# A change to a kernel

A Trainium2 kernel in Tile. Each change is traced through the code before it is run; then its result is given, and at the end why.

## The inputs

From the reference program:

~~~python
D_MODEL = 2048
BATCH = 1
SEQ = 256
DEPTH = 1
HEAD_DIM = 128
BRANCH_WIDTH = D_MODEL // 2
N_BRANCH = 3
PLE_DIM = 256
NORM_EPS = 1e-6
LRU_BLOCK = 64
LRU_BLOCKS = BRANCH_WIDTH // LRU_BLOCK
CONV_WIDTH = 4
LRU_C = 8.0
NSA_HEADS = BRANCH_WIDTH // HEAD_DIM
NSA_KV_HEADS = 2
NSA_GROUP = NSA_HEADS // NSA_KV_HEADS
NSA_KV_WIDTH = NSA_KV_HEADS * HEAD_DIM
CMP_BLOCK = 32
CMP_STRIDE = 16
CMP_HIDDEN = 256
SEL_BLOCK = 64
SEL_TOPK = 16
WINDOW = 512
NSA_Q_BLOCK = 32
FOX_HEADS = BRANCH_WIDTH // HEAD_DIM
FOX_Q_BLOCK = 128
FORGET_BIAS = 3.0
N_IN = sum(size for _, size in IN_SPLITS)
kernel_name = 'hybrid_rglru_nsa_fox_block'
~~~

The reference program's inputs, by name, type and shape:

~~~text
x: float32 [1, 256, 2048]
p: float32 [1, 1, 256, 256]
ln_gain: float32 [1, 2048]
w_in: float32 [1, 2048, 15904]
b_in: float32 [1, 15904]
conv_w: float32 [1, 4, 1024]
conv_b: float32 [1, 1024]
lru_wa: float32 [1, 16, 64, 64]
lru_ba: float32 [1, 1024]
lru_wx: float32 [1, 16, 64, 64]
lru_bx: float32 [1, 1024]
lru_lambda: float32 [1, 1024]
cmp_w1: float32 [1, 2, 4096, 256]
cmp_w2: float32 [1, 2, 256, 128]
cmp_pos: float32 [1, 2, 32, 128]
nsa_q_gain: float32 [1, 128]
nsa_k_gain: float32 [1, 128]
fox_q_gain: float32 [1, 128]
fox_k_gain: float32 [1, 128]
w_branch: float32 [1, 3, 1024, 2048]
w_out: float32 [1, 2048, 2048]
w_ple: float32 [1, 256, 2048]
ple_gain: float32 [1, 2048]
w_ple_gate: float32 [1, 2048, 2048]
~~~

## The kernel

This version passes the check below. Parts that the changes do not touch are left out, as marked.

~~~python
from collections import deque
from contextlib import ExitStack
import numpy as np
import concourse.bass as bass
import concourse.tile as tile
from concourse import mybir
from concourse._compat import with_exitstack
F32 = mybir.dt.float32
R32 = mybir.dt.float32r
AF = mybir.ActivationFunctionType
OP = mybir.AluOpType
AX = mybir.AxisListType
P = 128
D = 2048
S = 256
# ... lines 16 to 25 left out
KT = D // P
# ... lines 27 to 36 left out
for _name, _n in (("ln_gain", 16), ("conv_w", 32), ("conv_b", 8), ("ba", 8), ("bx", 8), ("lam", 8),
                  ("nq", 1), ("nk", 1), ("fq", 1), ("fk", 1), ("pos", 64), ("lru_x", 8), ("cmp", 4),
                  ("lru_gate", 8), ("nsa_gate", 8), ("fox_gate", 8), ("merge", 48), ("ple", 16)):
# ... lines 40 to 48 left out
NSA = [f"nsa{g}{p}{t}" for g in range(2) for p in range(2) for t in range(2)]
ROWS = [
    ("kk", 0, [("k_slc", 0, 256), ("k_win", 0, 256)]),
# ... lines 52 to 55 left out
] + [(nm, c, [(nm, 512 * c, 512)]) for c in range(2) for nm in ("fox_q", "fox_k", "fox_v")]
def segments(cols):
    return [(OFF[nm] + a, n) for nm, a, n in cols]
def plan():
    def item(kind, key, ks, n, src, rows=2, needs=(), starts=(), **more):
        return [dict(kind=kind, key=key, k=i, nk=rows, n=n, src=src, first=i == 0, last=i + rows == ks,
# ... lines 62 to 96 stand in the diff
        out += item("gate", (c0, n), KT, n, ("w_ple_gate", None, [(c0, n)]), rows=1024 // n,
                    needs=lambda k: (f"ht{k // 4}",))
    at = 0
    for h in out:
        h["off"] = at
        at += h["nk"] * P * h["n"]
    return out, at
class Clock:
    def __init__(self):
        self.t = {"pe": 0.0, "v": 0.0, "a": 0.0, "g": 0.0, "d": 0.0}
        self.uses = {}
        self.tables = None
    def add(self, which, cost, out, ins, late=0.0):
        start = self.t[which]
        regions = [(out, True)] + [(x, False) for x in ins]
        spans = []
        for ap, writes in regions:
            free = list(ap.ap)[1:]
            lo = ap.offset
            hi = lo + sum(s * (n - 1) for s, n in free)
            name = ap.tensor.name
            spans.append((name, lo, hi, writes))
            for l, h, t, w, e in self.uses.get(name, ()):
                if (writes or w) and l <= hi and lo <= h:
                    start = max(start, t + (0.0 if e == which else 60.0))
        if which == "pe" and start > self.t["pe"] + 100: PRED.append((round(self.t["pe"]), round(start - self.t["pe"]), out.tensor.name))
        end = start + cost
        self.t[which] = end
        low = min(self.t[x] for x in ("pe", "v", "a"))
        for name, lo, hi, writes in spans:
            kept = [u for u in self.uses.get(name, ()) if u[2] > low and not (u[0] >= lo and u[1] <= hi and writes)]
            self.uses[name] = kept + [(lo, hi, end + late, writes, which)]
# ... lines 129 to 132 left out
class Metered:
    def __init__(self, eng, clock, which):
        self.eng, self.clock, self.which = eng, clock, which
    def __getattr__(self, name):
        call, clock, which = getattr(self.eng, name), self.clock, self.which
        def run(out, *args, **kw):
# ... lines 139 to 143 left out
            if name == "dma_start":
                clock.add("d", n * out.shape[0] * 4 / 331.0, out, [], 2000.0)
                return r
            if which == "pe":
                moving = args[1] if name == "matmul" else out
                parts = 1 if moving.dtype == R32 else 2
                cost = parts * max(50.0, n * (1 if name == "transpose" else parts) / 2.4 + 2.5)
            elif which == "a":
                func = args[1]
                tables = {AF.Sigmoid: 1, AF.Sqrt: 2, AF.Exp: 3}.get(func, clock.tables)
                if func == AF.Tanh and clock.tables == 2:
                    tables = 3
                cost = 140.0 + 0.833 * n + (1300.0 if tables != clock.tables else 0.0)
                clock.tables = tables
# ... lines 158 to 160 left out
                cost = 1000.0
            clock.add(which, cost, out, ins)
# ... lines 163 to 169 stand in the diff
        self.most = most
        self.clock = clock
# ... lines 172 to 177 stand in the diff
        self.urgent.append((name, gen))
    def tick(self, hurry=False):
        while len(self.active) < self.most and self.pending:
            self.active.append(self.pending.popleft())
        for group in (self.urgent, self.active):
            for task in list(group):
                if self.clock.behind() > self.slack and not hurry:
                    return
                try:
                    if next(task[1]) and group is self.active:
                        group.remove(task)
# ... lines 189 to 194 stand in the diff
    def take(self, n=1):
        while True:
            ready = [x for x in self.free if x[1] <= self.clock.t["pe"]]
# ... lines 198 to 202 left out
    def back(self, *banks):
        self.free += [(b, self.clock.done()) for b in banks]
    def settle(self):
        t = self.clock.done()
# ... lines 207 to 212 stand in the diff
@with_exitstack
def block_kernel(ctx: ExitStack, tc: tile.TileContext, io):
    nc = tc.nc
    clock = Clock()
    V, A, T, G, Q = (Metered(e, clock, n) for e, n in ((nc.vector, "v"), (nc.scalar, "a"), (nc.tensor, "pe"),
                                                      (nc.gpsimd, "g"), (nc.sync, "d")))
    pool = lambda name, bufs=1, **k: ctx.enter_context(tc.tile_pool(name=name, bufs=bufs, **k))
    cp = pool("cp")
# ... lines 221 to 228 stand in the diff
    ctx.enter_context(tc.manual_schedule())
    uid = [0]
    def nm(s):
        uid[0] += 1
        return f"{s}_{uid[0]}"
    def big(shape, dt=F32, name="b8"):
        return k8.tile(shape, dt, tag="k8", name=nm("k8_" + name))
    def mid(shape, dt=F32, name="b4"):
        return k4.tile(shape, dt, tag="k4", name=nm("k4_" + name))
    def two(shape, dt=F32, name="b2"):
        return k2.tile(shape, dt, tag="k2", name=nm("k2_" + name))
    def one(shape, dt=F32, name="b1"):
        return k1.tile(shape, dt, tag="k1", name=nm("k1_" + name))
    def sml(shape, dt=F32, name="s"):
        return sp.tile(shape, dt, tag="sp", name=nm("sp_" + name))
    def f(ap):
# ... lines 245 to 251 stand in the diff
            V.tensor_tensor(lo, src, f(hi), op=OP.subtract)
        else:
            A.activation(hi, src, AF.Copy, scale=scale)
# ... lines 255 to 262 left out
    for h in halves:
        h["cost"] = h["nk"] * h["n"] * (0.85 if h["kind"] == "cmp" else 2.56)
    def issue(h, k=0, nk=None):
        m, n = h["nk"] * h["n"], h["n"]
        nk = nk or h["nk"]
        if k == 0:
            h["raw"] = wp.tile([P, 1024], F32, tag="raw", bufs=RAW, name=nm("raw"))
        Q.dma_start(h["raw"][:, k * n:(k + nk) * n],
                    bass.AP(tensor=wsrc.tensor, offset=wsrc.offset + h["off"] + k * n, ap=[[m, P], [1, nk * n]]))
    def cut(h, k=0, nk=None):
        m, n = h["nk"] * h["n"], h["n"]
        nk = nk or h["nk"]
        if k == 0:
            h["whl"] = [wp.tile([P, 1024], R32, tag=x, bufs=AHEAD + 1, name=nm(x)) for x in ("wh", "wl")]
        wh, wl = h["whl"]
        ks = slice(k * n, (k + nk) * n)
# ... lines 279 to 282 left out
    def by_rows(h, x):
        if h["first"]:
            turn[0] ^= 1
        n = h["n"]
        out = [mains[2 * turn[0] + t][:, :n] for t in range(NT)]
# ... lines 288 to 293 stand in the diff
        return out
    def by_cols(h, x):
        if h["first"]:
            turn[0] ^= 1
        nct = h["n"] // P
        out = [mains[2 * turn[0] + c // 2][:, (c % 2) * S:(c % 2 + 1) * S] for c in range(nct)]
# ... lines 300 to 305 stand in the diff
        return out
    def banks_of(h):
        nct = h["n"] // P
        return [(mains[2 * turn[0] + q][:, :min(2, nct - 2 * q) * S], 2 * q, min(2, nct - 2 * q))
                for q in range((nct + 1) // 2)]
    def halves_of(pairs_):
        return lambda k: (pairs_[k // 8][0][:, k % 8, :], pairs_[k // 8][1][:, k % 8, :])
    st = {}
    xT = [big([P, 8, S], name="xT") for _ in range(2)]
    cst = cp.tile([P, N_CST], F32, name="cst")
    vec = cp.tile([P, N_VEC], F32, name="vec")
    def x_pair(i):
        return xT[i // 4][:, 2 * (i % 4):2 * (i % 4) + 2, :]
    A.dma_start(vec, io["vec"])
# ... lines 320 to 325 left out
    A.dma_start(cst, io["cst"])
# ... lines 327 to 330 left out
    def vcol(name, i=0):
        return vec[:, VEC[name] + i:VEC[name] + i + 1]
    e_dram = dp.tile([P, KT, S], F32, name="e_dram")
# ... lines 334 to 338 left out
    for _ in range(WARM):
        T.matmul(banks[0][:, :P], ones, ones, start=True, stop=True)
    def rsqrt(out, ss, n):
        V.tensor_scalar(out, ss, 1.0 / n, EPS, op0=OP.mult, op1=OP.add)
        rows, m = out.shape[0], out.shape[1]
        G.tensor_tensor(out, out, half_n[:rows, :m], op=OP.pow)
    def softplus(out, x, n):
        a, b, c, d = (sml([P, n], name="spl") for _ in range(4))
        V.scalar_tensor_tensor(a, x, -1.0, x, op0=OP.mult, op1=OP.max)
        A.activation(a, a, AF.Exp, scale=-1.0)
        V.tensor_scalar(b, a, 2.0, None, op0=OP.add)
        V.reciprocal(b, b)
        V.tensor_tensor(a, a, b, op=OP.mult)
        V.tensor_tensor(b, a, a, op=OP.mult)
# ... lines 353 to 355 left out
        V.scalar_tensor_tensor(c, c, 1.0, a, op0=OP.add, op1=OP.mult)
        V.tensor_scalar(d, x, 0.0, None, op0=OP.max)
        V.scalar_tensor_tensor(out, c, 2.0, d, op0=OP.mult, op1=OP.add)
    def squares(x, acc, first):
        if first:
            A.activation(acc, x, AF.Square)
        else:
            sq = two([P, 2, S], name="sq")
            A.activation(sq, x, AF.Square)
            V.tensor_tensor(acc, acc, sq, op=OP.add)
    def row_scales(name, acc):
        b, = yield from side.take()
        for t in range(NT):
            for i in range(2):
                T.matmul(banks[b][:, 2 * t:2 * t + 2], acc[:, i, t * P:(t + 1) * P], ones[:, :2],
                         start=i == 0, stop=i == 1)
        yield True
        r = sml([P, 4], name="rsc")
        rsqrt(r, banks[b][:, :4], D)
# ... lines 375 to 383 stand in the diff
        st[name] = out
    hn = [(big([P, 8, S], R32, name="hnh"), big([P, 8, S], R32, name="hnl")) for _ in range(2)]
    spc = cp.tile([P, 8], F32, name="spc")
    spn = cp.tile([P, 8], F32, name="spn")
    gqn = cp.tile([P, 1], F32, name="gqn")
    gqf = cp.tile([P, 1], F32, name="gqf")
    bg = cp.tile([P, NT, 24], F32, name="bg")
    ff = cp.tile([P, NT, 8], F32, name="ff")
    cq = cp.tile([P, NT, 8], F32, name="cq")
    vch, vcl = (cp.tile([NCMP, 2, P], R32, name=n) for n in ("vch", "vcl"))
    xacc = two([P, 2, S], name="xacc")
    def hn_first(i, ks=range(2)):
        hi, lo = (t[:, 2 * (i % 4):2 * (i % 4) + 2, :] for t in hn[i // 4])
        for k in ks:
            split(hi[:, k, :], lo[:, k, :], x_pair(i)[:, k, :], vcol("ln_gain", 2 * i + k))
    def hn_scale(i):
        for k in range(2):
            x = x_pair(i)[:, k, :]
            V.scalar_tensor_tensor(x, x, vcol("ln_gain", 2 * i + k), st["rs"], op0=OP.mult, op1=OP.mult)
    def hn_again(i):
        split(*(t[:, 2 * (i % 4):2 * (i % 4) + 2, :] for t in hn[i // 4]), x_pair(i))
    def vec_task():
# ... lines 406 to 411 left out
        V.tensor_scalar(spc, spc, 8.0, None, op0=OP.mult)
        V.tensor_scalar(gqn, vcol("nq"), SCALE, None, op0=OP.mult)
        V.tensor_scalar(gqf, vcol("fq"), SCALE, None, op0=OP.mult)
# ... lines 415 to 441 stand in the diff
            t = one([P, S], name="th")
            x = dst[:, k0 + c, :]
            A.activation(t, ps, AF.Tanh, bias=hb, scale=0.5)
            A.activation(x, ps, AF.Identity, bias=hb, scale=0.5)
            V.scalar_tensor_tensor(x, t, 1.0, x, op0=OP.add, op1=OP.mult)
            if c % 2:
# ... lines 448 to 454 stand in the diff
        wd = mid([P, 2, 2, P], name="wd")
        G.dma_start(wd, io["wd"][:, 2 * i:2 * i + 2])
        for c in range(2):
            ct = 2 * i + c
            V.tensor_scalar(uc[:, c, :], u[:, ct, :], vcol("conv_w", 4 * ct + 3), vcol("conv_b", ct),
                            op0=OP.mult, op1=OP.add)
            for s in (1, 2, 3):
                V.scalar_tensor_tensor(uc[:, c, s:], u[:, ct, :S - s], vcol("conv_w", 4 * ct + 3 - s),
# ... lines 463 to 466 left out
        wds = mid([P, 2, 2, 2, P], R32, name="wds")
        wdh, wdl = wds[:, 0], wds[:, 1]
        split(wdh, wdl, wd)
        yield from side.settle()
        bs = yield from side.take(2)
        for c in range(2):
# ... lines 473 to 478 stand in the diff
            ct = 2 * i + c
            A.activation(rec[:, c, :], banks[bs[c]][:, :S], AF.Sigmoid, bias=vcol("ba", ct))
            A.activation(inp[:, c, :], banks[bs[c]][:, S:], AF.Sigmoid, bias=vcol("bx", ct))
        side.back(*bs)
        yield True
        for c in range(2):
            ct = 2 * i + c
            A.activation(th[:, c, :], rec[:, c, :], AF.Tanh, scale=spc[:, ct:ct + 1])
        for c in range(2):
            ct = 2 * i + c
            A.activation(rec[:, c, :], rec[:, c, :], AF.Exp, scale=spn[:, ct:ct + 1])
        V.tensor_tensor(inp, inp, uc, op=OP.mult)
        yield True
        A.activation(uc, rec, AF.Square)
        V.scalar_tensor_tensor(th, uc, 1.0, th, op0=OP.add, op1=OP.mult)
        yield True
        A.activation(th, th, AF.Sqrt)
        V.tensor_tensor(th, th, inp, op=OP.mult)
        yield True
# ... lines 498 to 503 stand in the diff
        for ap, c, m in banks:
            x = dst[:, c:c + m, :]
            V.tensor_tensor(x, ap.rearrange("p (a s) -> p a s", s=S),
                            st["rs"][:, None, :].to_broadcast([P, m, S]), op=OP.mult)
            for i in range(c, c + m):
                A.activation(dst[:, i, :], dst[:, i, :], AF.Identity, bias=vcol(name, k0 + i))
            yield True
    def cmp_task(banks):
# ... lines 512 to 517 stand in the diff
            src = z[:, 2 * kv:2 * kv + 2, :]
            win = bass.AP(tensor=src.tensor, offset=src.offset,
# ... lines 520 to 524 left out
            xs = big([P, NR, 4 * NCMP], R32, name="xs")
            split(xs[:, :, :2 * NCMP], xs[:, :, 2 * NCMP:], x)
            st["xs"].append(xs)
            yield True
    def cmp_end():
        b = st["cmpb"]
        w2 = two([P, 2, 2, P], name="w2")
        G.dma_start(w2, io["w2"])
        hs = two([4 * NCMP, 512], name="hs")
        A.activation(hs, banks[b][:4 * NCMP, :], AF.Copy)
        yield from side.settle()
        for q in range(4):
            T.matmul(banks[b][:, q * 32:q * 32 + 30], hs[:, q * P:(q + 1) * P], sel[:4 * NCMP, :], start=True, stop=True)
        yield True
        hp = banks[b][:, :4 * 32].rearrange("p (q i) -> p q i", q=4)[:, :, :30]
        hid, sg = (one([P, 4, 30], name="hid") for _ in range(2))
        A.activation(sg, hp, AF.Tanh, scale=0.5)
        V.tensor_scalar(sg, sg, 1.0, 0.5, op0=OP.add, op1=OP.mult)
        V.tensor_tensor(hid, hp, sg, op=OP.mult)
        yield from side.settle()
        for q in range(2):
            T.matmul(banks[b][:30, 128:256], hid[:, q, :], w2[:, 0, q, :], start=q == 0, stop=q == 1)
        for g in range(2):
            for q in range(2):
                T.matmul(banks[b][:NCMP, 256 + g * P:256 + (g + 1) * P], hid[:, 2 + q, g * NCMP:(g + 1) * NCMP],
                         w2[:, 1, q, :], start=q == 0, stop=q == 1)
        yield True
        split(vch, vcl, banks[b][:NCMP, 256:512].rearrange("p (g d) -> p g d", g=2))
        ss, kc = sml([P, 1], name="kcs"), one([P, P], name="kc")
        A.activation(kc[:30, :], banks[b][:30, 128:256], AF.Square, accum_out=ss[:30, :])
        rsqrt(ss[:30, :], ss[:30, :], HD)
        yield True
        V.tensor_scalar(kc[:30, :], banks[b][:30, 128:256], ss[:30, :], None, op0=OP.mult)
        yield from side.settle()
        T.transpose(banks[b][:, :30], kc[:30, :], ident[:30, :30])
        yield True
        src = banks[b][:, :30].rearrange("p (g i) -> p g i", g=2)
        yield from side.wait("kk")
        split(st["kh"][:, :, 256:256 + NCMP], st["kl"][:, :, 256:256 + NCMP], src, vcol("nk"))
        side.back(b)
        yield True
    def norm_rows(z, n, dst):
        m = n // P
        ss = sml([P, NT, m], name="nss")
        for t in range(NT):
            junk = two([P, m, P], name="junk")
            A.activation(junk.rearrange("p h d -> p (h d)"), z[t], AF.Square)
            V.tensor_reduce(ss[:, t, :], junk, axis=AX.X, op=OP.add)
        yield True
        flat = ss.rearrange("p t h -> p (t h)")
        rsqrt(flat, flat, HD)
        yield True
        for t in range(NT):
            V.tensor_tensor(dst(t), z[t].rearrange("p (h d) -> p h d", h=m),
                            ss[:, t, :, None].to_broadcast([P, m, P]), op=OP.mult)
        yield True
    def kk_task(z):
        zn = [two([P, 4, P], name="zn") for _ in range(NT)]
        yield from norm_rows(z, 512, lambda t: zn[t])
        yield from side.settle()
        for sw in range(2):
            b, = yield from side.take()
            for g in range(2):
                for t in range(NT):
                    c = g * S + (1 - t if sw else t) * P
                    T.transpose(banks[b][:, c:c + P], zn[t][:, 2 * sw + g, :], ident)
            yield True
            c = 0 if sw else 272
            split(st["kh"][:, :, c:c + S], st["kl"][:, :, c:c + S], banks[b].rearrange("p (g k) -> p g k", g=2),
                  vcol("nk"))
            side.back(b)
            yield True
    def nsa_task(g, pr, t):
        yield from side.wait(f"q{g}", "kks", "cmpend", "vec")
        heads = [4 * g + 2 * pr, 4 * g + 2 * pr + 1]
# ... lines 600 to 605 stand in the diff
        yield True
        qh, ql = one([P, 2, P], R32, name="qh"), one([P, 2, P], R32, name="ql")
        split(qh, ql, banks[b][:, :S].rearrange("p (a q) -> p a q", a=2), gqn)
        side.back(b)
        yield from side.settle()
        m, s = sml([P, 2, 3], name="m"), sml([P, 2, 3], name="sm")
        pc = sml([P, 2, 16], name="pc")
        p = mid([P, 2, 2, n * P], name="prob")
        def soft(a, sc):
            for i, (o, x, msk) in enumerate(zip((pc[:, a, :], p[:, a, 0, :], p[:, a, 1, :]), sc,
                                                (cmask[:, t, :], mask[:, P * (2 - n):2 * P], mask[:, P:P + n * P]))):
                V.tensor_tensor_reduce(o, x, msk, -1.0, FLOOR, OP.add, OP.min, m[:, a, i:i + 1])
            for i, o in enumerate((pc[:, a, :], p[:, a, 0, :], p[:, a, 1, :])):
                A.activation(o, o, AF.Exp, bias=m[:, a, i:i + 1], scale=-1.0, accum_out=s[:, a, i:i + 1])
        if t == 0:
# ... lines 621 to 624 left out
            for a in range(2):
                x = banks[bs[a]]
                soft(a, (x[:, 128:144], x[:, 144:272], x[:, :128]))
                side.back(bs[a])
                yield True
        else:
            for a in range(2):
                b0, b1 = yield from side.take(2)
                mm3(banks[b0][:, :272], qh[:, a, :], ql[:, a, :], kh[:, g, :272], kl[:, g, :272], True, True)
                mm3(banks[b1][:, :256], qh[:, a, :], ql[:, a, :], kh[:, g, 272:], kl[:, g, 272:], True, True)
                yield True
# ... lines 636 to 641 stand in the diff
        V.tensor_tensor(s6, s6, bg[:, t, 3 * heads[0]:3 * heads[0] + 6], op=OP.mult)
        for a in range(2):
# ... lines 644 to 649 stand in the diff
        for a in range(2):
            for i in range(2 * n):
                c = i % n * P
                T.transpose(at[a][:, i * P:(i + 1) * P], p[:, a, i // n, c:c + P], ident)
        yield True
        pth, ptl = mid([P, 2 * n, 2, P], R32, name="pth"), mid([P, 2 * n, 2, P], R32, name="ptl")
# ... lines 656 to 662 stand in the diff
        yield True
        pch, pcl = one([16, 2, P], R32, name="pch"), one([16, 2, P], R32, name="pcl")
        split(pch, pcl, banks[b][:16, 256:512].rearrange("p (a q) -> p a q", a=2))
        yield from side.settle()
        out = banks[b][:, :S]
        for i in range(2 * n):
            sw, blk = divmod(i, n)
            blk = n - 1 - blk if sw else blk
            rh = pth[:, i].rearrange("p a q -> p (a q)")
            rl = ptl[:, i].rearrange("p a q -> p (a q)")
# ... lines 673 to 682 stand in the diff
        yield from side.wait("vec")
        x, lf = sml([P, 2 * 8], name="nf"), sml([P, 2 * 8], name="lf")
        V.tensor_scalar(x, ff.rearrange("p t h -> p (t h)"), -1.0, None, op0=OP.mult)
        softplus(lf, x, 16)
        yield from side.settle()
# ... lines 688 to 693 left out
        G.dma_start(c_dram, c)
        yield from side.settle()
# ... lines 696 to 699 left out
        side.back(b)
        yield True
    def fox_task(h):
# ... lines 703 to 709 stand in the diff
        for i, x in enumerate((fq, fk)):
# ... lines 711 to 713 left out
        qh, ql, kh, kl = (one([P, S], R32, name="fx") for _ in range(4))
        split(qh, ql, banks[b][:, :S], gqf)
        split(kh, kl, banks[b][:, S:], vcol("fk"))
        side.back(b)
        yield from side.settle()
# ... lines 719 to 721 left out
        bias = two([P, 3 * P], name="fbias")
# ... lines 723 to 728 stand in the diff
        for t in range(NT):
            V.tensor_tensor_reduce(p[:, cols[t]], banks[b][:, cols[t]], bias[:, cols[t]], -1.0, FLOOR,
# ... lines 731 to 737 stand in the diff
            V.tensor_scalar(p[:, cols[t]], p[:, cols[t]], s[:, t:t + 1], None, op0=OP.mult)
        vh, vl = (one([P, S], R32, name="fx") for _ in range(2))
        split(vh, vl, fv[:, h].rearrange("p t d -> p (t d)"))
        yield from side.settle()
# ... lines 742 to 744 left out
        yield True
# ... lines 746 to 755 stand in the diff
        yield True
# ... lines 757 to 762 stand in the diff
            if gate is not None:
                V.tensor_tensor(s, s, gate[:, i:i + 2, :], op=OP.mult)
            split(yh[:, i:i + 2, :], yl[:, i:i + 2, :], s)
            side.done.add(f"{name}{i // 2}")
# ... lines 767 to 778 stand in the diff
    def split_cols(name, dst, src, j, scale=None):
# ... lines 780 to 783 left out
    def rows_chunk(h, out):
        what, c, n, bias = h["what"], h["key"], h["n"], st["bias"]
        if what == "fox_v":
            if c == 0:
                st["fv"] = big([P, 8, NT, P], name="fv")
            for t in range(NT):
# ... lines 790 to 806 stand in the diff
                st["vh"], st["vl"] = vv[:, 0], vv[:, 1]
            for t in range(NT):
                split(st["vh"][:, c, t], st["vl"][:, c, t], z[t][:, :256].rearrange("p (g d) -> p g d", g=2))
                b = bg[:, t, 16 * c:16 + 8 * c]
                A.activation(b, z[t][:, 256:272 - 8 * c], AF.Tanh, scale=0.5)
# ... lines 812 to 815 left out
                side.add("forget", forget_task())
# ... lines 817 to 823 stand in the diff
        else:
# ... lines 825 to 831 stand in the diff
    def cols_chunk(h, out):
        what, c = h["what"], h["key"]
        if what == "cmp":
            side.urge("cmpx", cmp_task(banks_of(h)))
            reader[turn[0]] = "cmpz"
        elif what == "lru_x":
            if c == 0:
                st["u"] = big([P, 8, S], name="u")
            read_by(f"lru_x{c}", unscaled(banks_of(h), st["u"][:, 4 * c:4 * c + 4, :], "lru_x", 4 * c))
        else:
            key = {"lru_gate": "gl", "nsa_gate": "gn", "fox_gate": "gf"}.get(what)
            if key:
                if c == 0:
                    st[key] = big([P, 8, S], name=key)
                read_by(f"{key}{c}", silu_cols(st[key], 4 * c, out, what))
                if what == "lru_gate":
                    if c == 0:
                        st["yl"] = big([P, 8, S], name="yl")
                    side.add(f"lru{2 * c}", lru_task(2 * c))
                    side.add(f"lru{2 * c + 1}", lru_task(2 * c + 1))
                return
            st["mg"] = mg = [two([P, 2, S], name="mg") for _ in range(2)]
            for i, ps in enumerate(out):
                A.activation(mg[i // 2][:, i % 2, :], ps, AF.Tanh, bias=vcol("merge", 4 * c + i), scale=0.5)
    def proj_chunk(h):
        b, j = divmod(h["key"], 4)
        if b == 0 and j == 0:
            st["merged"] = [big([P, 8, S], name="merged") for _ in range(2)]
        for ap, c, _ in banks_of(h):
# ... lines 861 to 882 left out
    def gate_chunk(h):
        c0, n = h["key"]
# ... lines 885 to 888 left out
            V.scalar_tensor_tensor(s, s, 1.0, st["ec"][:, c:c + m, :].rearrange("p a s -> p (a s)"),
                                   op0=OP.add, op1=OP.mult)
            V.tensor_tensor(s, s, st["h"][k // 8][:, k % 8:k % 8 + m, :].rearrange("p a s -> p (a s)"), op=OP.add)
            Q.dma_start(io["out"][:, k:k + m, :], s.rearrange("p (a s) -> p a s", s=S))
    def before(h):
        if h["kind"] == "rows":
            st["bias"] = b = wp.tile([P, 512], F32, tag="bias", bufs=1, name=nm("bias"))
# ... lines 896 to 901 left out
        elif h["kind"] == "gate":
            c0, n = h["key"]
# ... lines 904 to 906 left out
    def need(h):
        wait = list(h["needs"])
        if h["first"] and h["kind"] != "cmp":
            if reader[turn[0] ^ 1]:
                wait.append(reader[turn[0] ^ 1])
            reader[turn[0] ^ 1] = None
        for name in wait:
            n = 0
            while name not in side.done:
                n += 1
                assert n < 2000, name
                clock.t["pe"] += 200.0
                side.tick(True)
            if n:
                STALLS.append((h["kind"], h["key"], h["k"], name, n))
# ... lines 922 to 928 left out
    for i, h in enumerate(halves):
        while issued <= i + (4 if i < 8 else LOADS) and issued < len(halves):
# ... lines 931 to 936 left out
        while ready <= i + (2 if i < 8 else AHEAD) and ready < len(halves):
            cut(halves[ready])
            ready += 1
        if i < 8:
            squares(x_pair(i), xacc, i == 0)
        if i == 8:
            side.urge("rs", row_scales("rs", xacc))
        kind = h["kind"]
# ... lines 945 to 950 stand in the diff
            out = by_cols(h, halves_of(hn))
        elif kind == "rows":
            out = by_rows(h, halves_of(hn))
        elif kind == "proj":
            by_cols(h, lambda k: (st["ys"][0][:, k, :], st["ys"][1][:, k, :]))
        elif kind == "out":
            by_cols(h, halves_of(st["mt"]))
        elif kind == "gate":
            by_cols(h, halves_of(st["ht"]))
        else:
            kv = h["key"]
            if h["first"] and kv == 0:
                st["cmpb"] = side.free.pop(0)[0]
            for k in range(h["nk"]):
                for q, w in enumerate((h["wh"], h["wl"])):
                    T.matmul(banks[st["cmpb"]][:4 * NCMP, kv * HID:(kv + 1) * HID], st["xs"][kv][:, h["k"] + k, :],
# ... lines 967 to 978 stand in the diff
                rows_chunk(h, out)
            elif kind == "proj":
                proj_chunk(h)
            elif kind == "out":
                out_chunk(h)
            elif kind == "gate":
                gate_chunk(h)
        if h["kind"] != "ple" and halves[min(i + 6, len(halves) - 1)]["kind"] == "ple" and "pT" not in st:
            st["pT"] = pT = two([P, 2, S], name="pT")
            G.dma_start(pT, io["pT"])
# ... lines 989 to 1005 stand in the diff
WARM = 8
LIMIT = 2000.0
MOST, MARGIN, CUT, SPARE = 3, 800.0, 1250.0, 1500.0
def stream(arrays):
    parts = []
    for h in plan()[0]:
        name, i, seg = h["src"]
        w = arrays[name] if i is None else arrays[name][i]
        rows = slice(h["k"] * P, (h["k"] + h["nk"]) * P)
        w = np.concatenate([w[rows, a:a + m] for a, m in seg], axis=1)
        parts.append(w.reshape(h["nk"], P, h["n"]).transpose(1, 0, 2).ravel())
    return np.concatenate(parts)
# ... lines 1018 to 1029 left out
def kernel(x, p, ln_gain, w_in, b_in, conv_w, conv_b, lru_wa, lru_ba, lru_wx, lru_bx, lru_lambda,
           cmp_w1, cmp_w2, cmp_pos, nsa_q_gain, nsa_k_gain, fox_q_gain, fox_k_gain, w_branch, w_out,
           w_ple, ple_gain, w_ple_gate):
# ... lines 1033 to 1036 left out
    bias = lambda nm, n: col(a(b_in)[OFF[nm]:OFF[nm] + n])
# ... lines 1038 to 1071 left out
~~~

## The check

Each version is built for the chip and then run in the instruction-level simulator with its race detector on. The run must end, and the outputs must be finite and agree with the reference within bounds. A version can fail by a data race, a semaphore race, a deadlock, NaN or inf, wrong values, a read of memory that it has not written, or a refusal by the build. The simulator fills memory that was never written with NaN and refuses most reads of bytes that still belong to an earlier tile. Tile gives a tile its slot at its first write; tiles of one tag take their slots in the order in which the code first writes them, while other ready work may be reordered; a deadlock over slots is found when the kernel is built. The race detector takes semaphore waits and drains, with what follows from them, as order. Queue order serves between TensorE's matmuls and transposes, except in the row-tile case below; on another engine it does not order a compute instruction's write after an earlier compute instruction's read, whatever the distance. It also counts as data races, when nothing orders them, two engines on one PSUM bank and 32-partition quadrant, reads included; two matmuls from different row tiles of one tiling mode into one bank and quadrant; and two Pool instructions in which different Q7 cores both read or both write the same 16 partitions, the cores being counted from each operand's start partition. A wait on an engine's compute instruction covers its earlier compute instructions. Most reads of SBUF or PSUM bytes last written under another tensor's name are refused, padding included.

## Change 1, to the kernel above

~~~diff
--- before.py
+++ after.py
@@ -62,35 +62,43 @@
                      starts=starts if i == 0 else (),
                      needs=needs(i) if callable(needs) else needs if i == 0 else (), **more)
                 for i in range(0, ks, rows)]
-    def cols(what, c, starts=(), parts=None):
+    def cols(what, c, starts=(), parts=None, needs=()):
         parts = parts or [(what, 512 * c, 512)]
-        return item("cols", c, KT, 512, ("w_in", None, segments(parts)), what=what, starts=starts)
+        return item("cols", c, KT, 512, ("w_in", None, segments(parts)), what=what, starts=starts, needs=needs)
     def rows(first, last):
         for r in range(first, last):
             what, c, parts = ROWS[r]
             yield item("rows", c, KT, sum(m for _, _, m in parts), ("w_in", None, segments(parts)), what=what,
-                       boff=sum(m for _, _, ps in ROWS[:r] for _, _, m in ps))
+                       needs=("ysplit13",) if what == "fox_v" else (), boff=sum(m for _, _, ps in ROWS[:r] for _, _, m in ps))
     out = cols("cmp", 0, parts=[("k_cmp", 0, 256), ("v_cmp", 0, 256)]) + cols("lru_x", 0) + cols("lru_x", 1)
     base = cols("lru_gate", 0) + cols("lru_gate", 1)
-    for r in rows(0, 3):
+    for r in rows(0, 5):
         base += r
-    for j in range(4):
-        base += item("ple", j, 2, 512, ("w_ple", None, [(512 * j, 512)]))
     cmp = [h for kv in range(2) for h in item("cmp", kv, NR, HID, ("cmp_w1", kv, [(0, HID)]), rows=4,
                                               needs=("cmpx",))]
-    for i in range(0, len(base), 2):
-        out += base[i:i + 2] + cmp[i // 2:i // 2 + 1]
-    for c, r in enumerate(rows(3, 5)):
-        out += r + cols("nsa_gate", c)
-    for r in rows(5, len(ROWS)):
-        out += r
+    for i in range(0, len(base), CR):
+        j = (i - C0) // CR
+        out += base[i:i + CR] + (cmp[j:j + 1] if j >= 0 else [])
+    out += cmp[j + 1:]
+    gate = cols("nsa_gate", 0) + cols("nsa_gate", 1)
+    if NG:
+        out += gate
     for c in range(12):
         b, j = divmod(c, 4)
-        out += cols("merge", c, starts=(f"ysplit{b}",) if j == 0 else ())
+        if c == 4:
+            if not NG:
+                out += gate
+            for i, r in enumerate(rows(5, len(ROWS))):
+                if i == 0:
+                    r[0]["starts"] = ("ysplit1",)
+                out += r
+        out += cols("merge", c, starts=(f"ysplit{b}",) if j == 0 and b != 1 else ())
         out += item("proj", c, 8, 512, ("w_branch", b, [(512 * j, 512)]),
                     needs=lambda k, b=b: (f"ysplit{b}{k // 2}",))
-        if c == 3:
-            out += cols("fox_gate", 0) + cols("fox_gate", 1)
+        if 0 <= c - PLE < 4:
+            out += item("ple", c - PLE, 2, 512, ("w_ple", None, [(512 * (c - PLE), 512)]))
+        if c == 7:
+            out += cols("fox_gate", 0, needs=[f"fox{i}" for i in range(8)]) + cols("fox_gate", 1)
     for j in range(4):
         out += item("out", j, KT, 512, ("w_out", None, [(512 * j, 512)]), needs=lambda k: (f"mt{k // 4}",))
     for c0, n in ((0, 512), (512, 512), (1024, 512), (1536, 256), (1792, 128), (1920, 128)):
@@ -163,7 +171,7 @@
             return r
         return run
 class Side:
-    def __init__(self, banks, most, clock):
+    def __init__(self, banks, most, clock, rooms):
         self.pending = deque()
         self.active = []
         self.urgent = []
@@ -172,6 +180,7 @@
         self.free = [(b, 0.0) for b in banks]
         self.done = set()
         self.slack = 0.0
+        self.rooms = dict(rooms)
     def add(self, name, gen):
         self.pending.append((name, gen))
     def urge(self, name, gen):
@@ -189,6 +198,7 @@
                         group.append(task)
                 except StopIteration:
                     self.done.add(task[0])
+                    TLOG.append((task[0], round(self.clock.t["pe"] / 1000)))
                     group.remove(task)
     def busy(self):
         return bool(self.pending or self.active or self.urgent)
@@ -207,6 +217,13 @@
         yield True
         while self.clock.t["pe"] < t:
             yield False
+    def room(self, **need):
+        while any(self.rooms[k] < n for k, n in need.items()):
+            yield False
+        self.give(**{k: -n for k, n in need.items()})
+    def give(self, **back):
+        for k, n in back.items():
+            self.rooms[k] += n
     def wait(self, *names):
         while not all(n in self.done for n in names):
             yield False
@@ -221,8 +238,8 @@
     wp = pool("wp")
     k8 = pool("k8", 11)
     k4 = pool("k4", 5)
-    k2 = pool("k2", 13)
-    k1 = pool("k1", 10)
+    k2 = pool("k2", 11)
+    k1 = pool("k1", 8)
     sp = pool("sp", 8)
     pp = pool("pp", 1, space=bass.MemoryType.PSUM)
     dp = pool("dp", 1, space=bass.MemoryType.DRAM)
@@ -245,7 +262,7 @@
         return ap.bitcast(F32)
     mains = [pp.tile([P, 512], F32, name=f"main{i}") for i in range(4)]
     banks = [pp.tile([P, 512], F32, name=f"bank{i}") for i in range(4)]
-    side = Side(range(4), MOST, clock)
+    side = Side(range(4), MOST, clock, ROOMS)
     def split(hi, lo, src, scale=None):
         if scale is None:
             A.activation(hi, src, AF.Copy)
@@ -288,6 +305,8 @@
         for k in range(h["nk"]):
             hi, lo = x(h["k"] + k)
             a, z = h["first"] and k == 0, h["last"] and k == h["nk"] - 1
+            if k and k == h["nk"] // 2 and MID:
+                side.tick()
             for t in range(NT):
                 ts = slice(t * P, (t + 1) * P)
                 mm3(out[t], hi[:, ts], lo[:, ts], h["wh"][:, k, :], h["wl"][:, k, :], a, z)
@@ -300,6 +319,8 @@
         for k in range(h["nk"]):
             hi, lo = x(h["k"] + k)
             a, z = h["first"] and k == 0, h["last"] and k == h["nk"] - 1
+            if k and k == h["nk"] // 2 and MID:
+                side.tick()
             for c in range(nct):
                 cs = slice(c * P, (c + 1) * P)
                 mm3(out[c], h["wh"][:, k, cs], h["wl"][:, k, cs], hi, lo, a and c % 2 == 0, z and c % 2 == min(1, nct - 1))
@@ -375,9 +396,8 @@
         dg = one([P, S], name="dg")
         for t in range(NT):
             V.tensor_scalar(dg[:, t * P:(t + 1) * P], ident, r[:, 2 * t:2 * t + 1], None, op0=OP.mult)
-        yield True
+        yield from side.settle()
         T.matmul(banks[b][:, S:], ones, dg, start=True, stop=True)
-        yield True
         out = one([P, S], name="rs")
         V.tensor_copy(out, banks[b][:, S:])
         side.back(b)
@@ -415,27 +435,26 @@
         yield True
     def ple_chunk(h):
         j = h["key"]
+        e = mid([P, 4, S], name="e")
+        for ap, c, m in banks_of(h):
+            A.activation(e[:, c:c + m, :].rearrange("p a s -> p (a s)"), ap, AF.Copy)
         if j == 0:
-            st["e"] = [big([P, 8, S], name="e") for _ in range(2)]
-        for ap, c, m in banks_of(h):
-            k = 4 * (j % 2) + c
-            A.activation(st["e"][j // 2][:, k:k + m, :].rearrange("p a s -> p (a s)"), ap, AF.Copy)
-    def ple_task():
-        e = st["e"]
-        acc = two([P, 2, S], name="eacc")
-        for k in range(0, KT, 2):
-            squares(e[k // 8][:, k % 8:k % 8 + 2, :], acc, k == 0)
+            st["eacc"] = two([P, 2, S], name="eacc")
+        side.urge(f"ple{j}", ple_task(j, e))
+    def ple_task(j, e):
+        yield True
+        G.dma_start(e_dram[:, 4 * j:4 * j + 4, :], e)
+        for k in (0, 2):
+            squares(e[:, k:k + 2, :], st["eacc"], j == 0 and k == 0)
             yield True
-        yield from side.settle()
-        yield from row_scales("ers", acc)
-        for k in range(KT):
-            x = e[k // 8][:, k % 8, :]
-            V.scalar_tensor_tensor(x, x, vcol("ple", k), st["ers"], op0=OP.mult, op1=OP.mult)
-            if k % 2:
-                yield True
-        for i in range(2):
-            G.dma_start(e_dram[:, 8 * i:8 * i + 8, :], e[i])
-        yield True
+        if j == 3:
+            yield from side.settle()
+            yield from row_scales("ers", st["eacc"])
+    def ple_scale(h):
+        c0, n = h["key"]
+        for k in range(n // P):
+            x = st["ec"][:, k, :]
+            V.scalar_tensor_tensor(x, x, vcol("ple", c0 // P + k), st["ers"], op0=OP.mult, op1=OP.mult)
     def silu_cols(dst, k0, out, name):
         for c, ps in enumerate(out):
             hb = vcol(name, k0 + c)
@@ -448,7 +467,7 @@
                 yield True
     def lru_task(i):
         yield from side.wait("vec", "lru_x0", "lru_x1", f"gl{i // 2}")
-        yield True
+        yield from side.room(k2=4, k4=2)
         u, g = st["u"], st["gl"]
         uc, ucl = two([P, 2, S], name="uc"), two([P, 2, S], R32, name="ucl")
         uch = two([P, 2, S], R32, name="uch")
@@ -473,6 +492,7 @@
             for q in range(2):
                 mm3(banks[bs[c]][:, q * S:(q + 1) * S], wdh[:, c, q, :], wdl[:, c, q, :],
                     uch[:, c, :], ucl[:, c, :], True, True)
+        side.give(k4=2)
         yield True
         rec, inp, th = (two([P, 2, S], name="lru") for _ in range(3))
         for c in range(2):
@@ -498,6 +518,7 @@
         for c in range(2):
             V.tensor_tensor_scan(inp[:, c, :], rec[:, c, :], th[:, c, :], 0.0, op0=OP.mult, op1=OP.add)
         V.tensor_tensor(st["yl"][:, 2 * i:2 * i + 2, :], inp, g[:, 2 * i:2 * i + 2, :], op=OP.mult)
+        side.give(k2=4)
         yield True
     def unscaled(banks, dst, name, k0):
         yield from side.wait("rs", "vec")
@@ -512,6 +533,7 @@
         z = mid([P, 4, S], name="zc")
         yield from unscaled(banks, z, "cmp", 0)
         side.done.add("cmpz")
+        yield from side.wait("lru_x1")
         st["xs"] = []
         for kv in range(2):
             x = mid([P, NR, 2 * NCMP], name="xf")
@@ -600,6 +622,7 @@
         qn, kh, kl, vh, vl = st["qn"], st["kh"], st["kl"], st["vh"], st["vl"]
         n = t + 1
         yield from side.settle()
+        yield from side.room(k1=2, k4=1)
         b, = yield from side.take()
         for a in range(2):
             T.transpose(banks[b][:, a * P:(a + 1) * P], qn[:, heads[a], t, :], ident)
@@ -636,6 +659,7 @@
                 soft(a, (banks[b0][:, 256:272], banks[b1][:, :256], banks[b0][:, :256]))
                 side.back(b0, b1)
                 yield True
+        side.give(k1=2)
         s6 = s.rearrange("p a w -> p (a w)")
         V.tensor_scalar(s6, s6, 1e-30, None, op0=OP.max)
         V.reciprocal(s6, s6)
@@ -644,6 +668,7 @@
             V.tensor_scalar(pc[:, a, :], pc[:, a, :], s[:, a, 0:1], None, op0=OP.mult)
             for w in range(2):
                 V.tensor_scalar(p[:, a, w, :], p[:, a, w, :], s[:, a, 1 + w:2 + w], None, op0=OP.mult)
+        yield from side.room(k4=2)
         yield from side.settle()
         bs = yield from side.take(n)
         at = [banks[bs[0]][:, :256], banks[bs[0]][:, 256:]] if t == 0 else [banks[x] for x in bs]
@@ -656,7 +681,9 @@
         for a in range(2):
             split(pth[:, :, a, :], ptl[:, :, a, :], at[a].rearrange("p (i q) -> p i q", q=P))
         side.back(*bs)
-        yield True
+        side.give(k4=1)
+        yield True
+        yield from side.room(k1=2)
         b, = yield from side.take()
         for a in range(2):
             T.transpose(banks[b][:16, 256 + a * P:256 + (a + 1) * P], pc[:, a, :], ident)
@@ -673,10 +700,9 @@
             mm3(out, vh[:, sw, blk, g, :], vl[:, sw, blk, g, :], rh, rl, i == 0, False)
         mm3(out, vch[:, g, :], vcl[:, g, :], pch[:NCMP].rearrange("p a q -> p (a q)"),
             pcl[:NCMP].rearrange("p a q -> p (a q)"), False, True)
-        yield True
-        yield from side.wait(f"gn{g}")
-        V.tensor_tensor(qn[:, heads[0]:heads[0] + 2, t, :], out.rearrange("p (a q) -> p a q", a=2),
-                        st["gn"][:, heads[0]:heads[0] + 2, t * P:(t + 1) * P], op=OP.mult)
+        side.give(k1=2, k4=2)
+        yield True
+        A.activation(qn[:, heads[0]:heads[0] + 2, t, :], out.rearrange("p (a q) -> p a q", a=2), AF.Copy)
         side.back(b)
         yield True
     def forget_task():
@@ -703,7 +729,7 @@
         c = h // 4
         yield from side.wait(f"fq{c}", f"fk{c}", f"fv{c}", "forget", "vec")
         fq, fk, fv = st["fq"], st["fk"], st["fv"]
-        yield True
+        yield from side.room(k1=5, k2=2)
         nck = one([P, S], name="nck")
         G.dma_start(nck, bass.AP(tensor=c_dram.tensor, offset=c_dram.offset + h * S, ap=[[0, P], [1, S]]))
         b, = yield from side.take()
@@ -723,6 +749,7 @@
         V.scalar_tensor_tensor(bias[:, :P], nck[:, :P], cq[:, 0, h:h + 1], mask[:, P:2 * P], op0=OP.add, op1=OP.add)
         V.scalar_tensor_tensor(bias[:, P:], nck, cq[:, 1, h:h + 1], mask[:, :S], op0=OP.add, op1=OP.add)
         yield True
+        side.give(k1=5)
         p = two([P, 3 * P], name="fprob")
         m, s = sml([P, 2], name="fm"), sml([P, 2], name="fs")
         cols = (slice(0, P), slice(P, 3 * P))
@@ -731,7 +758,9 @@
                                    OP.add, OP.min, m[:, t:t + 1])
             A.activation(p[:, cols[t]], p[:, cols[t]], AF.Exp, bias=m[:, t:t + 1], scale=-1.0, accum_out=s[:, t:t + 1])
         side.back(b)
-        yield True
+        side.give(k2=1)
+        yield True
+        yield from side.room(k1=2, k2=2)
         V.tensor_scalar(s, s, 1e-30, None, op0=OP.max)
         V.reciprocal(s, s)
         for t in range(NT):
@@ -746,10 +775,12 @@
         pth, ptl = two([P, 3 * P], R32, name="fpth"), two([P, 3 * P], R32, name="fptl")
         split(pth, ptl, banks[b][:, :3 * P])
         side.back(b)
+        side.give(k2=1)
         yield from side.settle()
         b, = yield from side.take()
         mm3(banks[b][:, :S], vh[:, :P], vl[:, :P], pth[:, :S], ptl[:, :S], True, False)
         mm3(banks[b][:, P:S], vh[:, P:], vl[:, P:], pth[:, S:], ptl[:, S:], False, True)
+        side.give(k1=2, k2=2)
         yield True
         A.activation(fq[:, h].rearrange("p t d -> p (t d)"), banks[b][:, :S], AF.Copy)
         side.back(b)
@@ -757,6 +788,8 @@
     def y_split(name, src, names, gate=None):
         yield from side.wait(*names)
         yield True
+        if "ys" not in st:
+            st["ys"] = (big([P, 8, S], R32, name="yh"), big([P, 8, S], R32, name="yl"))
         yh, yl = st["ys"]
         for i in range(0, 8, 2):
             s = src[:, i:i + 2, :]
@@ -767,12 +800,10 @@
             yield True
     def start(name):
         if name == "ysplit0":
-            st["ys"] = (big([P, 8, S], R32, name="yh"), big([P, 8, S], R32, name="yl"))
             side.urge(name, y_split(name, st["yl"], [f"lru{q}" for q in range(4)]))
-            for hh in range(8):
-                side.add(f"fox{hh}", fox_task(hh))
         elif name == "ysplit1":
-            side.urge(name, y_split(name, st["qn"].rearrange("p h t q -> p h (t q)"), NSA))
+            side.urge(name, y_split(name, st["qn"].rearrange("p h t q -> p h (t q)"),
+                                    NSA + ["gn0", "gn1"], st["gn"]))
         else:
             side.urge(name, y_split(name, st["fq"].rearrange("p h t q -> p h (t q)"),
                                     [f"fox{q}" for q in range(8)] + ["gf0", "gf1"], st["gf"]))
@@ -790,17 +821,19 @@
                 V.tensor_tensor(st["fv"][:, 4 * c:4 * c + 4, t, :], out[t].rearrange("p (h d) -> p h d", h=4),
                                 bias.rearrange("p (h d) -> p h d", h=4), op=OP.add)
             side.done.add(f"fv{c}")
+            for hh in range(4 * c, 4 * c + 4):
+                side.add(f"fox{hh}", fox_task(hh))
             return
         z = [two([P, 512], name="z") for _ in range(NT)]
         for t in range(NT):
             V.tensor_tensor(z[t][:, :n], out[t], bias[:, :n], op=OP.add)
         if what == "kk":
-            kk = big([P, 2, 2, 2 * S + 16], R32, name="kk")
+            kk = cp.tile([P, 2, 2, 2 * S + 16], R32, name="kk")
             st["kh"], st["kl"] = kk[:, 0], kk[:, 1]
             for x in (kk[:, 0], kk[:, 1]):
                 V.memset(f(x[:, :, 256 + NCMP:272]), 0.0)
             side.done.add("kk")
-            side.add("kks", kk_task(z))
+            side.urge("kks", kk_task(z))
         elif what == "vs":
             if c == 0:
                 vv = big([P, 2, 2, NT, 2, P], R32, name="vv")
@@ -817,7 +850,7 @@
         elif what == "nsa_q":
             if c == 0:
                 st["qn"] = big([P, 8, NT, P], name="qn")
-            side.add(f"q{c}", norm_rows(z, 512, lambda t: st["qn"][:, 4 * c:4 * c + 4, t, :]))
+            side.urge(f"q{c}", norm_rows(z, 512, lambda t: st["qn"][:, 4 * c:4 * c + 4, t, :]))
             for pr in range(2):
                 for t in range(NT):
                     side.add(f"nsa{c}{pr}{t}", nsa_task(c, pr, t))
@@ -825,7 +858,7 @@
             key = "fq" if what == "fox_q" else "fk"
             if c == 0:
                 st[key] = big([P, 8, NT, P], name=key)
-            side.add(f"{key}{c}", norm_rows(z, 512, lambda t: st[key][:, 4 * c:4 * c + 4, t, :]))
+            side.urge(f"{key}{c}", norm_rows(z, 512, lambda t: st[key][:, 4 * c:4 * c + 4, t, :]))
     def read_by(name, gen):
         side.urge(name, gen)
         reader[turn[0]] = name
@@ -945,6 +978,8 @@
         need(h)
         if h["first"]:
             before(h)
+        if kind == "gate" and h["k"] == h["nk"]:
+            ple_scale(h)
         if kind == "ple":
             by_cols(h, lambda k: (pTh[:, k, :], pTl[:, k, :]))
         elif kind == "cols":
@@ -967,12 +1002,10 @@
                              w[:, k, :], start=h["first"] and k == 0 and q == 0 and kv == 0,
                              stop=h["last"] and k == h["nk"] - 1 and q == 1 and kv == 1)
             if h["last"] and kv == 1:
-                side.add("cmpend", cmp_end())
+                side.urge("cmpend", cmp_end())
         if h["last"]:
             if kind == "ple":
                 ple_chunk(h)
-                if h["key"] == 3:
-                    side.add("ple", ple_task())
             elif kind == "cols":
                 cols_chunk(h, out)
             elif kind == "rows":
@@ -989,17 +1022,26 @@
         if halves[min(i + 3, len(halves) - 1)]["kind"] == "ple" and "pTs" not in st:
             st["pTs"] = pTh, pTl = two([P, 2, S], R32, name="pTh"), two([P, 2, S], R32, name="pTl")
             split(pTh, pTl, st["pT"])
-        if 15 <= i < 23:
-            hn_scale(i - 15)
-        if 17 <= i < 25:
-            hn_again(i - 17)
+        for j in range(8):
+            if i == SC[0] + int(SC[2] * j):
+                hn_scale(j)
+            if i == SC[1] + int(SC[2] * j):
+                hn_again(j)
         for name in h["starts"]:
             start(name)
         ahead = [x["cost"] for x in halves[i + 1:i + 6]]
         side.slack = LIMIT if True else min([sum(ahead[:j + 1]) - j * CUT for j in range(1, len(ahead))] or [1e9]) - SPARE
         side.tick()
     assert not side.busy()
+PLE = 6
+ROOMS = dict(k1=7, k2=8, k4=5)
+C0 = 8
+CR = 3
+NG = True
+MID = True
+SC = (16, 18, 1.5)
 STALLS = []
+TLOG = []
 PRED = []
 RAW, LOADS = 4, 5
 AHEAD = 3
~~~

### Trace

1. Hunks in order.
   - `plan()` reorders the stream: base is `lru_gate` plus `rows(0, 5)`, cmp halves come in by `C0`/`CR`, then nsa_gate. The fox rows go before merge 4, ple after proj 6 to 9, and fox_gate after proj 7.
   - `Side` gains `room`/`give` counters.
   - Pools: k2 13→11, k1 10→8.
   - `MID` adds a tick inside `by_rows`/`by_cols`.
   - `row_scales` settles before its matmul.
   - ple: `e` becomes four k4 tiles, stored unscaled; `ple_scale` scales `ec` later.
   - lru, nsa and fox tasks take and give rooms.
   - nsa writes `qn` with a ScalarE copy, and the gate moves into `y_split`.
   - `ys` is created lazily, and `kk` moves to `cp`.
   - The norm tasks and `cmp_end` are urged. `hn_scale`/`hn_again` follow `SC`.

2. Stream indices. Base has 16 + 5·8 = 56 halves. `range(0, 56, 3)` ends at i=54. j is -3, -2, -1 for i=0, 3, 6, then 0 at i=9, and (54-8)//3 = 15 at the end. `out += cmp[j + 1:]` appends what is left, so no cmp half is lost or repeated whatever `NR` is. `stream` reads the same `plan()`, so offsets agree. ROWS 0 to 4 and 5 to 10 are each emitted once, and `boff` comes from r.

3. Is hn overwritten while the unscaled form is still wanted? lru_x1 is halves 16 to 23 and reads pair j at half 16+j. `hn_again(j)` is issued after half 18+int(1.5j): 18, 19, 21, 22, 24, 25, 27, 28. That is after 16+j for each j. The first scaled reader, lru_gate 0, reads pair j at 24+j, and 28 < 31 for j=7. `hn_scale` at 16+int(1.5j) precedes each by two halves. Closed.

4. Is `st["rs"]` there at half 16? `row_scales` is urged at 8 and needs only a few ticks; there are two ticks per half for eight halves of about 2.6 us each. The added settle waits for the 1000 ns pow and the diagonal build, which fits the interval.

5. Does a mid-half tick disturb an accumulation group? Side tasks write `banks`, while the groups in `by_rows` and `by_cols` write `mains`; the cmp group writes one of `banks`, but that bank is popped from `side.free`, so no side task takes it while the group is open; no two live PSUM tiles share a bank. `turn` changes only in main code. Queue order serves between the TensorE instructions.

6. SBUF. `kk` is 2·2·528·4 = 8448 B added to `cp`. Removing it from k8 takes that tag's largest printed tile to 8192 B: 11·256 = 2816 B saved. k2 saves 4096 and k1 saves 2048, 8960 in all, above 8448. It fits.

7. k8 slots (11), in write order. xT 2, hn 4, u, xs 2, gl, yl make 11. vv and qn come next; xT is dead after half 28, so both fit: hn 4, u, xs 2, gl, yl, vv, qn = 11. gn follows the last cmp half, with xs gone. ysplit0 needs all lru tasks, so u and gl are dead: hn 4, yl, vv, qn, gn, ys 2 = 10. merged comes after ysplit0 and without yl: 11.

8. fq and fk are then the tight point: hn 4, vv, qn, gn, ys 2, merged 2 = 11. fq needs vv dead, and fk needs qn or gn dead too. Is that forced? Only fox_v has `needs=("ysplit13",)`, so fk's write is not gated; it is urged one chunk before. It holds only if the nsa tasks and ysplit1 have been issued by then. Between nsa_q and the end of fox_k lie 1 + 16 + 48 + 16 halves, about 160 ticks, for eight nsa tasks at three at a time. That leaves ample room, but by schedule and not by a wait. fv is gated: hn 4, ys 2, merged 2, fq, fk, fv = 11.

9. k4 (5). lru holds 2 and gives after its matmuls. nsa holds 1 and asks for 2 more; three nsa hold 3, leaving 2, so one always proceeds and gives. The uncounted `e` tiles are written at proj 6 and later, after ysplit1 has ended every nsa task. No cycle of rooms is found.

10. k1 (8, room 7). nsa gives its 2 before asking for k4, and asks again later. Fox takes 5, gives 5, takes 2. rs or ers is the one uncounted long-lived tile, 7 + 1 = 8. ers is born after ple 3 (proj 9), when fox_gate's `needs` on fox0 to fox7 has already ended the fox tasks.

11. k2 (11, room 8). Two lru tasks hold at most 4 each: uc with rec, inp, th. kk's z pair plus one junk makes 11; zn replaces z one by one and also peaks at 11. At proj 7: pTh, pTl, eacc, mg 2 make 5, plus up to 2 per fox task across a yield, and sq. Three fox tasks all holding pth/ptl would make 12. By then 45 halves have passed since fox_v 1, so that coincidence looks unlikely.

12. sp (8) has no room. Three nsa tasks between their two `soft` calls would hold m, s, pc each, 9 in all. `MOST` is 3 in both versions, but the interleaving has changed, so the old order does not close this. Four banks, two per task, limit the coincidence; the bank-timing lines are partly hidden. It stays open.

13. Values. `ple_scale` runs once per gate item, at the second half: k == nk for n=512 (2), 256 (4), 128 (8). ec's local index runs to n/P, as in `gate_chunk`. The squares are taken from unscaled e, as before. The gn gate is applied once, in `y_split`, which waits for `gn0`, `gn1`. ysplit1 rewrites ys after proj 0 to 3 and ysplit2 after proj 7, in program order with tracked dependencies.

14. Engines. The new ScalarE copy reads PSUM and writes SBUF fp32, which the Trainium skill's PSUM page permits for ScalarE. GpSimd DMAs touch only SBUF and DRAM.

15. Weighing. No fault is certain. The riskiest new access is fk's first write, held safe by the distance and by `needs=("ysplit13",)` just after it. A slot deadlock through sp, k2 or fk is the leading way to fail. The rooms and pool sizes add up exactly, so the forecast is a pass.

Verdict before the run: it passes the check (chance of passing: 62 in 100).

### Result

The version passed the check.

## Why change 1 passed

A near version deadlocked:

~~~text
DeadlockException: Deadlock detected!
Tile bias_596_4070 (needed by I-4071, InstDMACopy from kernel.py::140) is waiting for a slot of tag 'bias' of pool 'wp' (bufs=1); all of that tag's slots are held by bias_555_3832.
Tile k8_fv_592_4055 (needed by I-4056, InstTensorTensor from kernel.py::140) is waiting for a slot of tag 'k8' of pool 'k8' (bufs=11); all of that tag's slots are held by k8_fk_551_3825, k8_fq_512_3592, k8_gn_395_2863, k8_hnh_7_125, k8_hnh_9_127, k8_hnl_10_128, k8_hnl_8_126, k8_kk_236_1890, k8_qn_356_2545, k8_vv_285_2145, k8_yl_140_1291.
[cut]
~~~

From that version to this one (the hunks that bear on the fault; 9 others are left out):

~~~diff
--- before.py
+++ after.py
@@ -70,26 +70,33 @@
             what, c, parts = ROWS[r]
             yield item("rows", c, KT, sum(m for _, _, m in parts), ("w_in", None, segments(parts)), what=what,
-                       boff=sum(m for _, _, ps in ROWS[:r] for _, _, m in ps))
+                       needs=("ysplit13",) if what == "fox_v" else (), boff=sum(m for _, _, ps in ROWS[:r] for _, _, m in ps))
     out = cols("cmp", 0, parts=[("k_cmp", 0, 256), ("v_cmp", 0, 256)]) + cols("lru_x", 0) + cols("lru_x", 1)
     base = cols("lru_gate", 0) + cols("lru_gate", 1)
-    for r in rows(0, 3):
+    for r in rows(0, 5):
         base += r
     cmp = [h for kv in range(2) for h in item("cmp", kv, NR, HID, ("cmp_w1", kv, [(0, HID)]), rows=4,
                                               needs=("cmpx",))]
-    for i in range(0, len(base), 2):
-        j = (i - C0) // 2
-        out += base[i:i + 2] + (cmp[j:j + 1] if j >= 0 else [])
-    for c, r in enumerate(rows(3, 5)):
-        out += r + cols("nsa_gate", c)
-    for r in rows(5, len(ROWS)):
-        out += r
+    for i in range(0, len(base), CR):
+        j = (i - C0) // CR
+        out += base[i:i + CR] + (cmp[j:j + 1] if j >= 0 else [])
+    out += cmp[j + 1:]
+    gate = cols("nsa_gate", 0) + cols("nsa_gate", 1)
+    if NG:
+        out += gate
     for c in range(12):
         b, j = divmod(c, 4)
-        out += cols("merge", c, starts=(f"ysplit{b}",) if j == 0 else ())
+        if c == 4:
+            if not NG:
+                out += gate
+            for i, r in enumerate(rows(5, len(ROWS))):
+                if i == 0:
+                    r[0]["starts"] = ("ysplit1",)
+                out += r
+        out += cols("merge", c, starts=(f"ysplit{b}",) if j == 0 and b != 1 else ())
         out += item("proj", c, 8, 512, ("w_branch", b, [(512 * j, 512)]),
                     needs=lambda k, b=b: (f"ysplit{b}{k // 2}",))
         if 0 <= c - PLE < 4:
             out += item("ple", c - PLE, 2, 512, ("w_ple", None, [(512 * (c - PLE), 512)]))
-        if c == 3:
+        if c == 7:
             out += cols("fox_gate", 0, needs=[f"fox{i}" for i in range(8)]) + cols("fox_gate", 1)
     for j in range(4):
@@ -690,7 +703,5 @@
         side.give(k1=2, k4=2)
         yield True
-        yield from side.wait(f"gn{g}")
-        V.tensor_tensor(qn[:, heads[0]:heads[0] + 2, t, :], out.rearrange("p (a q) -> p a q", a=2),
-                        st["gn"][:, heads[0]:heads[0] + 2, t * P:(t + 1) * P], op=OP.mult)
+        A.activation(qn[:, heads[0]:heads[0] + 2, t, :], out.rearrange("p (a q) -> p a q", a=2), AF.Copy)
         side.back(b)
         yield True
@@ -790,9 +801,8 @@
     def start(name):
         if name == "ysplit0":
-            side.urge(name, y_split(name, st["yl"], [f"lru{q}" for q in range(4)] + NSA))
-            for hh in range(8):
-                side.add(f"fox{hh}", fox_task(hh))
+            side.urge(name, y_split(name, st["yl"], [f"lru{q}" for q in range(4)]))
         elif name == "ysplit1":
-            side.urge(name, y_split(name, st["qn"].rearrange("p h t q -> p h (t q)"), NSA))
+            side.urge(name, y_split(name, st["qn"].rearrange("p h t q -> p h (t q)"),
+                                    NSA + ["gn0", "gn1"], st["gn"]))
         else:
             side.urge(name, y_split(name, st["fq"].rearrange("p h t q -> p h (t q)"),
@@ -817,5 +829,5 @@
             V.tensor_tensor(z[t][:, :n], out[t], bias[:, :n], op=OP.add)
         if what == "kk":
-            kk = big([P, 2, 2, 2 * S + 16], R32, name="kk")
+            kk = cp.tile([P, 2, 2, 2 * S + 16], R32, name="kk")
             st["kh"], st["kl"] = kk[:, 0], kk[:, 1]
             for x in (kk[:, 0], kk[:, 1]):
~~~

The tight place is the eleven-slot `k8` tag when `fv` is first written. Main code writes it in `rows_chunk`, not a side task.

In the near version the fox rows precede merge 0. The message lists eleven holders: four hn tiles, `yl`, `kk`, `qn`, `vv`, `gn`, `fq`, `fk`. `yl` is read by ysplit0, started only at merge 0, and `qn` by ysplit1, later still, so neither can be released before `fv`. `kk`, `vv` and `gn` go free only once every nsa task is issued, which nothing placed before `fv` awaited. The `bias` wait is likely a consequence: the blocked add that writes `fv` reads the held bias.

Here the fox rows come at `if c == 4:`, after proj 0 to 3, whose `needs` wait until ysplit0 has read `yl`; `kk` sits in `cp`; and `needs=("ysplit13",) if what == "fox_v" else ()` drives the side tasks until ysplit1 has read `qn` and `gn`. ysplit1 waits for all of `NSA`, so `vv` is finished too. The count at `fv` is then hn 4, ys 2, merged 2, fq, fk, fv: 11. The rule, that a tile needs a free slot at its first write, is stated in the check; the message shows `fv` waiting for one at I-4056.

On a chip. No chip run of this version is shown, and a pass in the simulator leaves that open.

The trace in hindsight. The forecast was right. Step 8 decided it: it found the `fv` gate and counted 11. Its margin for `fk`, about 160 ticks, recounts (81 halves, two ticks each but one for the cmp half) but is scheduling, not a wait.

Step 15 is false in "The rooms and pool sizes add up exactly": step 12 counts 9 `sp` tiles against 8 slots and step 11 counts 12 `k2` tiles against 11, so those pools rest on task timing. Step 15 is also wrong that `needs=("ysplit13",)` "just after it" helps to hold `fk` safe: as step 8 says, that wait does not gate the write of `fk`, and the ticks it drives advance the norm task of `fk` together with ysplit1. Step 11's "looks unlikely" is a guess, and step 12 rested partly on left-out lines.

The pass settles, for this build's order, the open doubts over `sp`, `k2` and `fk`.

To carry over. When a change reorders the work that fills a pool tag with no spare slot, list the live tiles at each first write and check that a wait, or code placed earlier, issues the last read of every tile that must go.
